# A change to a kernel

A Trainium2 kernel in Tile. Each change is traced through the code before it is run; then its result is given, and at the end why.

## The inputs

From the reference program:

~~~python
D_MODEL = 1024
BATCH = 1
SEQ = 512
DEPTH = 1
EPS = 1e-6
A_HEAD_DIM = 64
A_HEADS_PER_GROUP = 4
A_GROUPS = ((128, 1), (512, 4), (2048, 16))
A_HEADS = A_HEADS_PER_GROUP * len(A_GROUPS)
A_WIDTH = A_HEADS * A_HEAD_DIM
A_OUT = A_HEADS_PER_GROUP * A_HEAD_DIM
A_ROT_DIM = A_HEAD_DIM // 4
A_ROPE_THETA = 500000.0
B_HEADS = 8
B_NOPE = 64
B_ROPE = 32
B_QK = B_NOPE + B_ROPE
B_V = 64
B_Q_RANK = 512
B_KV_RANK = 256
B_ROPE_THETA = 10000.0
B_BLOCK = 128
B_OUT = B_HEADS * B_V
D_FF = 4 * D_MODEL
IN_A = 3 * A_WIDTH
IN_B = B_Q_RANK + B_KV_RANK + B_ROPE
IN_G = 2 * D_MODEL
IN_TOTAL = IN_A + IN_B + IN_G
CHUNK = 64
Q_BLOCK = 128
NEG_BIG = -1e30
EXP_CLIP = 60.0
D_MIX = D_MODEL
N_MIXERS = 4
GROUP_W = D_MIX // N_MIXERS
S5_CH = 16
S5_GROUPS = GROUP_W // S5_CH
S5_STATE = 64
S5_DT_MIN = 1e-3
S5_DT_MAX = 1e-1
HG_HEADS = 4
HG_DH = GROUP_W // HG_HEADS
FOX_HEADS = 4
FOX_DH = GROUP_W // FOX_HEADS
ML_HEADS = 4
ML_DH = GROUP_W // ML_HEADS
ML_CONV = 4
F32 = jnp.float32
def setup_inputs(seed=0):
    out = dict(first_inputs(seed))
    for name, value in second_inputs(seed + 1).items():
        if name != "x":
            out[name + "_2"] = value
    return out
def setup_inputs(seed=0):
    import zlib
    import numpy as np
    out = dict(_drawn_inputs(seed))
    spreads = {}
    factors = {'b_gate': 7.981,
     's5_lambda_re_2': 64.0,
     's5_c_re_2': 2.726,
     'mix_gain_2': 5.301,
     'ln_mix_pre_2': 3.481,
     'ln_mix_post_2': 4.694,
     'ln_ffn_pre_2': 4.369,
     'ln_ffn_post_2': 22.994,
     's5_b_re_2': 2.791,
     's5_b_im_2': 2.947,
     's5_c_im_2': 5.696}
    for name, (base, spread) in spreads.items():
        noise = np.random.default_rng([zlib.crc32(name.encode()), seed]).standard_normal(out[name].shape)
        drawn = base * np.exp(spread * noise) if base else spread * noise
        out[name] = jnp.asarray(drawn.astype(out[name].dtype))
    for name, factor in factors.items():
        out[name] = (out[name] * factor).astype(out[name].dtype)
    return out
~~~

## The kernel

This version passes the check below. Parts that the changes do not touch are left out, as marked.

~~~python
import math
from contextlib import ExitStack, contextmanager
import numpy as np
import concourse.bass as bass
import concourse.tile as tile
from concourse import mybir
from concourse._compat import with_exitstack
F32 = mybir.dt.float32
F32R = mybir.dt.float32r
BF16 = mybir.dt.bfloat16
U32 = mybir.dt.uint32
I32 = mybir.dt.int32
AF = mybir.ActivationFunctionType
OP = mybir.AluOpType
AX = mybir.AxisListType
D = 1024
T = 512
KD = D // 128
EPS = 1e-6
NEG = -1e30
# ... lines 21 to 24 left out
def _units():
# ... lines 26 to 29 left out
    for g in range(3):
        for nm in ("q", "k", "v"):
# ... lines 32 to 34 left out
            for h, (k0, n) in enumerate(TMK[len(c)]):
                u[f"A{nm}{g}", h] = ("w_in", rows(k0, n), c)
# ... lines 37 to 54 left out
    for m in range(8):
        for g, n in enumerate(FF1):
            u["ff2", m, g] = ("w_ff2", rows(sum(FF1[:g]), n), list(range(128 * m, 128 * m + 128)))
    for nm, c0 in (("s5u", 0), ("hq", 256), ("hf", 512), ("fq", 1280), ("fk", 1536), ("mq", 2052), ("mk", 2308)):
        for m in range(2):
            u[nm, m] = ("w_in_2", rows(0, 8), list(range(c0 + 128 * m, c0 + 128 * m + 128)))
    for nm, c0 in (("hi", 768), ("hg", 1024), ("fv", 1792), ("mv", 2564), ("mo", 2820)):
# ... lines 62 to 64 left out
        for h, (k0, n) in enumerate(TMK[len(c)]):
# ... lines 66 to 71 left out
    for m in range(8):
        for g, n in enumerate(FF2):
# ... lines 74 to 91 left out
def _perm(g):
    n = np.arange(T)
# ... lines 94 to 96 left out
def _rope(tok, theta, rot):
    half = rot // 2
    f = np.float32
    inv = f(theta) ** (-(np.arange(half, dtype=f) * f(2.0) / f(rot)))
# ... lines 101 to 103 left out
def _consts():
# ... lines 105 to 117 left out
    ms = [np.where(o, 0.0, NEG) for o in ok]
    c["mask"] = np.concatenate(ms, 1).astype(np.float32)
# ... lines 120 to 135 left out
def _hmasks():
# ... lines 137 to 139 left out
    for L in (1, 2, 4, 8, 16, 32):
        m.append((s // (2 * L) == t // (2 * L)) & ((s // L) % 2 == 0) & ((t // L) % 2 == 1))
    return np.concatenate(m, 1).astype(np.uint32)
def pack(inp):
# ... lines 144 to 155 left out
    for k, (o, n) in PV.items():
        pv[:, o:o + n] = inp[k].reshape(n, 128).T
    xT = np.ascontiguousarray(inp["x"].reshape(T, KD, 128).transpose(2, 1, 0))
# ... lines 159 to 173 left out
    put("d", np.ascontiguousarray(inp["s5_d_2"].reshape(8, 32).T))
    put("gb", np.broadcast_to(inp["gate_bias_2"][None, :], (128, 12)))
    put("conv", inp["mlstm_conv_w_2"].reshape(4, 4, 128).transpose(2, 1, 0))
    put("wglu", inp["s5_w_glu_2"].reshape(2, 128, 256).transpose(1, 0, 2))
    return {"xT": xT, "wp": wp, "pv": pv, "cst": np.ascontiguousarray(cst), "p2": p2, "hm": _hmasks()}
@with_exitstack
def program(ctx: ExitStack, tc: tile.TileContext, A, out):
    nc = tc.nc
# ... lines 182 to 188 stand in the diff
    psum = ctx.enter_context(tc.tile_pool(name="ps", bufs=1, space=bass.MemoryType.PSUM))
    dram = ctx.enter_context(tc.tile_pool(name="scr", bufs=1, space=bass.MemoryType.DRAM))
    class CTX:
        pass
    @contextmanager
    def phase(name, **bufs):
# ... lines 195 to 199 left out
    def u(nm="u", dt=F32, tag="u"):
        if tag in GLOBAL:
            return gpool.tile([128, 512], dt, name=nm, tag=tag, bufs=GLOBAL[tag])
        return CTX.up.tile([128, 512], dt, name=nm, tag=tag, bufs=CTX.bufs[tag])
    def acc():
        return psum.tile([128, 512], F32, name="acc", tag="acc", bufs=4)
    def mps():
        return psum.tile([128, 512], F32, name="mps", tag="mps", bufs=2)
    def ops():
        return psum.tile([128, 512], F32, name="ops", tag="ops", bufs=2)
    def small(n, nm="s", bufs=8, p=128):
        return CTX.sp.tile([p, n], F32, name=nm, tag=f"s{nm}", bufs=bufs)
    pv = cp.tile([128, NPV], F32, name="pv")
    nc.scalar.dma_start(out=pv, in_=A["pv"])
# ... lines 214 to 223 left out
    def wload(keys, pieces=1, between=None, eng=DVE):
        tiles = []
        for key in keys:
            _, r, c = UNITS[key]
            n = len(r) * len(c)
            new = lambda nm, dt, bufs: wpool.tile([128, 1024], dt, name=nm, tag=nm, bufs=bufs)[:, 0:n]
            tiles.append((new("wraw", F32, WB[0]), new("whi", F32R, WB[1]), new("wlo", F32R, WB[1]),
                          UOFF[key], n, len(r)))
        for p in range(pieces):
            cut = lambda n: slice(p * n // pieces, (p + 1) * n // pieces)
            for raw, hi, lo, o, n, nk in tiles:
                nc.sync.dma_start(out=raw[:, cut(n)],
                                  in_=A["wp"][o:o + 128 * n].rearrange("(p n) -> p n", p=128)[:, cut(n)])
# ... lines 237 to 244 left out
    def wunit(*key):
        return wload([key[0] if len(key) == 1 else key])[0]
    def ktiles(units, col=0, n=128):
        return [(hi[:, k, col:col + n], lo[:, k, col:col + n]) for hi, lo in units for k in range(hi.shape[1])]
    def wtile(keys, eng=DVE):
        return ktiles([wload([key], eng=eng)[0] for key in keys])
    def wrows(nm, n, eng=DVE):
        return ktiles([wload([(nm, h)], eng=eng)[0] for h in range(len(TMK[n]))], 0, n)
    def mm3(ps, w, x, first, last):
        PE.matmul(ps, lhsT=w[0], rhs=x[0], start=first, stop=False)
        PE.matmul(ps, lhsT=w[0], rhs=x[1], start=False, stop=False)
        PE.matmul(ps, lhsT=w[1], rhs=x[0], start=False, stop=last)
# ... lines 257 to 265 left out
    def last_pe():
        return next(i for i in reversed(nc.cur_bb.bb.instructions) if i.engine == mybir.EngineType.PE)
    ALL = slice(0, T)
    HALF = (slice(0, 256), slice(256, 512))
    def lin(ps, w, xs, ts=ALL, ks=None):
        n = len(xs)
        for k in ks or range(n):
            mm3(ps, w[k], (xs[k][0][:, ts], xs[k][1][:, ts]), k == 0, k == n - 1)
    def lin_fm(xs, keys, eng=DVE):
        ps = acc()
        lin(ps, wtile(keys, eng), xs)
        return ps
    @contextmanager
    def in_order(engine):
        ins = nc.cur_bb.bb.instructions
        mark = ins[-1]
        yield
        start = next(k for k in reversed(range(len(ins))) if ins[k] is mark) + 1
        prev = None
        for i in [i for i in ins[start:] if i.engine == engine]:
            if prev is not None:
                tc.add_manual_dep(i, prev.name, mybir.DependencyInfo(
                    mybir.DependencyClass.NoSync, mybir.DependencyReason.DATA), reason="in order")
            prev = i
    def woven(steps, hooks):
        with in_order(mybir.EngineType.PE):
            for i, st in enumerate(steps):
                st()
                if i + 1 in hooks:
                    hooks[i + 1]()
            for i in sorted(hooks):
                if i > len(steps):
                    hooks[i]()
    def layer(ms, keys, xs, sink, first=0, carry=None, last=0, post=None, nxt=None, ahead=(), late=None):
        n = len(xs)
        head, body, tail = ms[:first], ms[first:len(ms) - last], ms[len(ms) - last:]
# ... lines 302 to 327 stand in the diff
            if i < len(ahead):
# ... lines 329 to 335 stand in the diff
            pss = {m: acc() for m in tail}
            for m in tail:
                lin(pss[m][:, HALF[0]], ws[m], xs, HALF[0])
                sink(m, pss[m][:, HALF[0]], HALF[0])
            woven([mm(pss[m][:, HALF[1]], ws[m], k, HALF[1]) for m in tail for k in range(n)],
                  {3: lambda: post.sums(HALF[0]), 13: lambda: post.spread(HALF[0])})
            for m in tail:
                sink(m, pss[m][:, HALF[1]], HALF[1])
            post.apply(HALF[0], nxt)
    class Fill:
        def __init__(self, lag=1):
            self.plan, self.later = [], [None] * lag
        def __call__(self, n=1):
            for _ in range(n):
                f = None
                while self.plan:
                    f = next(self.plan[0], 0)
# ... lines 353 to 355 left out
                    self.plan.pop(0)
# ... lines 357 to 360 left out
    def lin_tm(ps, xs, pick, w, c0, n):
        K = len(xs)
        for k in range(K):
            wh, wl = w[k]
            xh, xl = pick(xs[k][0]), pick(xs[k][1])
            mm3(ps, (xh, xl), (wh[:, c0:c0 + n], wl[:, c0:c0 + n]), k == 0, k == K - 1)
    class SumSq:
        def __init__(self):
            self.t, self.seen, self.extra = None, set(), {}
        def add(self, src, ts=ALL, eng=None, keep=False):
# ... lines 371 to 373 left out
            if n == (0, T):
                if not self.seen:
                    self.seen = {(h.start, h.stop) for h in HALF}
                    ACT.activation(self.t, src, AF.Square)
                else:
                    for h in HALF:
# ... lines 380 to 390 left out
        def sums(self, picks=None, ts=ALL):
            ps = mps()
            if picks is None:
                parts = []
                for h in HALF:
                    if ts.start <= h.start < ts.stop:
                        for t in (0, 128):
                            parts.append([self.t[:, h.start + t:h.start + t + 128]] +
                                         [e[:, t:t + 128] for e in self.extra.get(h.start, ())])
            else:
                parts = [[p(self.t)] for p in picks]
            for i, p in enumerate(parts):
                for n, a in enumerate(p):
                    PE.matmul(ps[0:a.shape[1], i:i + 1], lhsT=a, rhs=ones[:, 0:1], start=(n == 0),
                              stop=(n == len(p) - 1))
            return ps[:, 0:len(parts)]
# ... lines 407 to 411 left out
        DVE.tensor_scalar(t.bitcast(I32), xh.bitcast(I32), 1, None, op0=OP.logical_shift_right)
# ... lines 413 to 418 left out
    def spread(r, n=4):
        ps = mps()
        for i in range(n):
            PE.matmul(ps[:, 128 * i:128 * i + 128], lhsT=r[:, i:i + 1].to_broadcast([128, 128]), rhs=ident,
                      start=True, stop=True)
        return ps
    class Post:
        def __init__(self, gk, old, new, pre=None):
            self.gk, self.old, self.new, self.pre, self.ss = gk, old, new, pre, SumSq()
            self.ys = [u("y", tag="h") for _ in range(8)]
        def sink(self, m, ps, ts, part=None):
            y = self.ys[m][:, ts]
            if part is None:
                ACT.copy(y, ps)
            else:
                DVE.tensor_tensor(y, ps, part, op=OP.add)
            self.ss.add(ps if part is None else y, ts, POOL, keep=(m == 7))
        def sums(self, ts):
            j0, n = ts.start // 128, (ts.stop - ts.start) // 128
            self.r = r = cp.tile([128, 4], F32, name="rpost", tag="rpost", bufs=4)[:, 0:n]
            sums = self.ss.sums(ts=ts)
            if self.pre is None:
                rsq(r, sums, D)
            else:
                p = self.pre[:, j0:j0 + n]
                q = cp.tile([128, 4], F32, name="rpost2", tag="rpost2", bufs=2)[:, 0:n]
                DVE.tensor_tensor(q, p, p, op=OP.mult)
                DVE.tensor_tensor(q, q, sums, op=OP.mult)
                rsq(r, q, D)
                DVE.tensor_tensor(r, r, p, op=OP.mult)
        def spread(self, ts):
            self.R = spread(self.r, 2)[:, 0:256]
        def apply(self, ts, nxt):
            ys = [y[:, ts] for y in self.ys]
            hs = []
            for m in (0, 4):
                h = gpool.tile([128, 4, 256], F32, name="hr", tag="hr", bufs=2)
                nc.sync.dma_start(out=h, in_=self.old[:, m:m + 4, ts])
                hs += [h[:, i] for i in range(4)]
            with in_order(mybir.EngineType.DVE):
                for m in range(10):
                    if m < 8:
                        DVE.tensor_tensor(ys[m], ys[m], self.R, op=OP.mult)
                    if 1 <= m < 9:
                        DVE.scalar_tensor_tensor(ys[m - 1], ys[m - 1], pvc(self.gk, m - 1), hs[m - 1],
                                                 op0=OP.mult, op1=OP.add)
                        if nxt is not None:
                            nxt.high(self.ys[m - 1], m - 1, ts)
                        else:
                            nc.sync.dma_start(out=self.new[:, m - 1, ts], in_=ys[m - 1])
                    if m >= 2 and nxt is not None:
                        nxt.low(self.ys[m - 2], m - 2, ts)
            if nxt is not None and ts.start:
                for m in range(8):
                    nc.sync.dma_start(out=self.new[:, m, :], in_=self.ys[m])
    class Pre:
        def __init__(self, gk):
            self.gk, self.ss = gk, SumSq()
            self.xs = [(u("xh", F32R, tag="xs"), u("xl", F32R, tag="xs")) for _ in range(KD)]
            self.r = cp.tile([128, 4], F32, name=f"r_{gk}")
            self.R = None
        def high(self, h, k, ts):
            ACT.activation(self.xs[k][0][:, ts], h[:, ts], AF.Copy, scale=pvc(self.gk, k))
            self.ss.add(h[:, ts], ts, POOL, keep=(k >= 6))
        def low(self, h, k, ts):
            hi, lo = self.xs[k]
            DVE.scalar_tensor_tensor(lo[:, ts], h[:, ts], pvc(self.gk, k), hi.bitcast(F32)[:, ts],
                                     op0=OP.mult, op1=OP.subtract)
        def rows(self):
            self.R = u("R")
        def sums(self, ts):
            rsq(self.r[:, ts.start // 128:ts.stop // 128], self.ss.sums(ts=ts), D)
        def spread(self, ts):
            ACT.copy(self.R[:, ts], spread(self.r[:, ts.start // 128:ts.stop // 128], 2)[:, 0:256])
    def rope(X, tab, rot, eng):
        m, h = X.shape[0:2]
        half = rot // 2
# ... lines 496 to 500 left out
        eng.tensor_tensor(t2[:, :, 0:half], X[:, :, half:rot], b(tab[:, rot:rot + half]), op=OP.mult)
        eng.tensor_tensor(t2[:, :, half:rot], X[:, :, 0:half], b(tab[:, rot + half:2 * rot]), op=OP.mult)
        eng.tensor_tensor(X, t1, t2, op=OP.add)
    def tokpick(g, j):
        if g == 0:
            return lambda a: a[:, 128 * j:128 * j + 128]
        return lambda a: a[:, j:T:4]
    def mix1(new):
# ... lines 509 to 514 left out
        xs = []
        ssx = SumSq()
        def inputs(p):
            for k in (2 * p, 2 * p + 1):
                nc.sync.dma_start(out=H[k], in_=A["xT"][:, k, :])
                xs.append(split(H[k], pvc("norm_mix_pre", k), tag="xs", nm="x"))
        NZ = 3
        ws = [ktiles([w]) for w in wload([("Bz", m) for m in range(NZ)], 4, inputs)]
        nc.sync.dma_start(out=cst, in_=A["cst"][:, 0:nr])
        nc.sync.dma_start(out=ropes, in_=A["cst"][:, nr:nm_])
        nc.gpsimd.dma_start(out=maskb, in_=A["cst"][:, nm_:nm_ + 768])
        POOL.tensor_copy(identb, ident)
        zp = [acc() for _ in range(NZ)]
        for k in range(KD):
            for m in range(NZ):
                mm3(zp[m], ws[m][k], xs[k], k == 0, k == KD - 1)
# ... lines 531 to 539 left out
        for m in range(NZ, 6):
            zsink(m, lin_fm(xs, [("Bz", m)]))
        def shpick(b):
            lo, hi = max(128 * b - 64, 0), min(128 * b + 64, T)
            return lambda a: a[:, lo:hi]
        picks = [tokpick(g, j) for g in range(2) for j in range(4)] + [shpick(b) for b in range(5)]
        rps = ssx.sums(picks)
# ... lines 547 to 550 left out
        RX = u("RX")
        ACT.copy(RX, spread(r_tm))
# ... lines 553 to 565 left out
        with in_order(mybir.EngineType.PE):
            gates, OA, OB = mixers1(xs, zs, r_tm, rho, RX, rp, maskb, shpick)
        mix = []
        for m in range(8):
# ... lines 570 to 573 left out
            pa, pb = acc(), acc()
# ... lines 575 to 579 left out
            POOL.tensor_tensor(ta, ta, tb, op=OP.add)
            mix.append(split(ta, 0.5, tag="g", nm="mx"))
        po = Post("norm_mix_post", A["xT"], new)
        pre = Pre("norm_mlp_pre")
        layer(list(range(8)), lambda m: [("out", m)], mix, po.sink, last=TAIL, post=po, nxt=pre)
        return po, pre
    def mixers1(xs, zs, r_tm, rho, RX, rp, maskb, shpick):
        fill = Fill(2)
        scr = dram.tile([3, T, 8], F32, name="scr")
        kpeT = u("kpeT")[0:32]
        QKV = {g: {} for g in range(3)}
        def proj_v(g):
# ... lines 592 to 594 left out
            for j in range(5 if g == 0 else 4):
                ps = acc()
                m = 64 if g == 0 and j in (0, 4) else 128
                lin_tm(ps[0:m, 0:n], xs, shpick(j) if g == 0 else tokpick(g, j), us, 0, n)
# ... lines 599 to 605 left out
                if g == 0:
                    kp = small(32, "kp", 3)
                    ACT.activation(kp[0:m], ps[0:m, 256:288], AF.Copy, scale=r_tm[0:m, rc:rc + 1])
                    rope(kp[0:m, None, :], rp("ropeS", j, 64)[0:m], 32, POOL)
# ... lines 610 to 614 left out
        def proj_qk(g, nm):
            us = wrows(f"A{nm}{g}", 256)
            res = QKV[g][nm] = [u(f"{nm}T", tag="g"), u(f"{nm}T", tag="g")]
            tps = {}
            for j in range(4):
                ps = acc()
                lin_tm(ps[:, 0:256], xs, tokpick(g, j), us, 0, 256)
# ... lines 622 to 625 left out
                rope(t.rearrange("p (h d) -> p h d", h=4)[:, :, 0:16], rp("ropeA", 4 * (g > 0) + j, 32), 16, POOL)
# ... lines 627 to 647 left out
        def rows_b():
            DVE.tensor_scalar(rq, rho[:, 0:4], sB, None, op0=OP.mult)
            ACT.copy(RK, spread(rho[:, 4:8]))
        def proj_qr():
            us = ktiles([wunit("uqr")], 0, 256)
            for j in range(4):
                ps = acc()
# ... lines 655 to 670 left out
        def proj_vb():
            us = ktiles([wunit("uv")], 0, 512)
            for j in range(4):
                ps = acc()
# ... lines 675 to 677 left out
        def proj_pair(p):
            w = wtile([("uq", p)])
            ps = acc()
# ... lines 681 to 687 left out
            w = wtile([("uk", p)])
            ps = acc()
# ... lines 690 to 698 left out
        class ItemA:
# ... lines 700 to 705 left out
            def blocks(self, j):
                if self.g:
                    return [(128 * j, 128, j)]
                lo, hi = max(128 * j - 64, 0), min(128 * j + 192, T)
# ... lines 710 to 713 left out
            def scores(self):
# ... lines 715 to 717 left out
                S, self.P = acc(), u("P")
                Sv, Pv = (self.view(x, 1)[:, :, :, 0, 0:W] for x in (S, self.P))
                for jj, j in enumerate(self.js):
# ... lines 721 to 729 left out
                for jj, j in enumerate(self.js):
# ... lines 731 to 737 left out
            def turn(self):
# ... lines 739 to 741 left out
                for jj, j in enumerate(self.js):
                    for a in range(2):
                        for b, (c0, w, _) in enumerate(self.blocks(j)):
# ... lines 745 to 749 left out
                else:
                    for b, (c0, w, _) in enumerate(self.blocks(self.j0)):
                        cpy(PTv[0:w, 0, :, b], tpv[0:w, 0, :, b])
            def out(self):
                g, jp, e = self.g, self.j0 // 2, self.e
                if (g, jp) not in pos:
                    pos[g, jp] = ops()
                po = pos[g, jp].rearrange("p (j h d) -> p j h d", j=2, h=4)
                PTv = self.view(self.PT, self.nb)
                for jj, j in enumerate(self.js):
                    for a in range(2):
                        h = 2 * a + e
                        for b, (c0, w, v) in enumerate(self.blocks(j)):
# ... lines 763 to 767 left out
        def weights_a():
# ... lines 769 to 771 left out
            for o, pat in enumerate(("(i p) e -> p i e", "(p i) e -> p i e")):
# ... lines 773 to 788 left out
            for (g, jp), o in OG.items():
                x = 4 * (g > 0) + 2 * jp
                ov = o.rearrange("p (j h d) -> p j h d", j=2, h=4)
                POOL.tensor_tensor(ov, ov, w[:, x:x + 2, g, :, None].to_broadcast([128, 2, 4, 64]), op=OP.mult)
        OA = []
        def combine_a():
            for a in range(2):
                ps = acc()
                for g in range(3):
                    for j in range(4):
                        dst = ps[:, 128 * j:128 * j + 128] if g == 0 else ps[:, j:T:4]
# ... lines 800 to 803 left out
        class ItemB:
            def __init__(self, p, i, e):
                self.p, self.i, self.e = p, i, e
            def scores(self):
# ... lines 808 to 810 left out
                S = acc()
# ... lines 812 to 824 left out
            def out(self):
                p, i, e = self.p, self.i, self.e
                if i == 0 and e == 0:
                    pos["b", p] = ops()
# ... lines 829 to 847 left out
        def gate(m, tag):
            w, ps = wtile([("G", m)]), acc()
            lin(ps, w, xs, ks=range(0, 4))
            yield
            lin(ps, w, xs, ks=range(4, 8))
            gt = gates[m] = u("gt", tag=tag)
            DVE.tensor_tensor(gt, ps, RX, op=OP.mult)
# ... lines 855 to 862 left out
        for g in range(3):
            fill.plan.extend([proj_v(g), proj_qk(g, "q"), proj_qk(g, "k")])
        fill.plan.extend([mixed([proj_qr(), proj_vb()], (0, 0, 1, 0, 1, 0, 1, 1)), proj_pair(0)] + [gate(m, "g") for m in order[0:2]])
# ... lines 866 to 875 left out
        for n in range(len(items) + 4):
            if n < len(items):
                if n >= 16 and (n - 16) % 8 == 0:
                    p = (n - 16) // 8
                    if p < 3:
                        fill.plan.append(proj_pair(p + 1))
                    else:
                        fill.plan.extend(gate(m, "z") for m in order[2:14])
# ... lines 884 to 902 left out
        fill.plan.extend(gate(m, "g") for m in order[14:16])
        while fill.plan:
            fill()
        return gates, OA, OB
    def groups(sizes, tiles, xs, sink, carry, down, hid, post, nxt, between=()):
# ... lines 908 to 910 left out
        for g, n in enumerate(sizes):
            ms = list(range(n0, n0 + n))
            todo = [x for m in ms[lead:] for x in tiles(m)]
            layer(todo, lambda key: [key], xs, sink, first=0 if g else HEAD, carry=carry)
            lead = 1 if g + 1 < len(sizes) else 0
            layer([x for m in range(n0 + n, n0 + n + lead) for x in tiles(m)], lambda key: [key], xs, sink)
# ... lines 917 to 919 left out
            layer(list(range(8)), lambda m: [down(m, g)], [hid[m] for m in ms],
                  lambda m, ps, ts: part(g, last, m, ps, ts), last=TAIL if last else 0, post=post, nxt=nxt)
            n0 += n
    def add_part(po):
        def sink(g, last, m, ps, ts):
            y = po.ys[m][:, ts]
            if g == 0:
                ACT.copy(y, ps)
            elif not last:
                DVE.tensor_tensor(y, ps, y, op=OP.add)
            else:
                po.sink(m, ps, ts, part=y)
        return sink
    def ffn1(carry, old, new, between):
        r2 = cp.tile([128, 4], F32, name="r2f")
        pre = carry[1]
        hid = {}
        def sink(key, ps, ts):
            m = key[1]
            if m not in hid:
                hid[m] = u("hidh", F32R, tag="hid"), u("hidl", F32R, tag="hid")
            hi, lo = (t[:, ts] for t in hid[m])
            a = u("relu")[:, ts]
            ACT.activation(a, ps, AF.Relu)
            ACT.activation(hi, a, AF.Square)
            POOL.tensor_tensor(a, a, a, op=OP.mult)
            DVE.tensor_tensor(lo, a, hi.bitcast(F32), op=OP.subtract)
        def stats():
            DVE.tensor_scalar(r2, pre.ss.sums(), 1.0 / D, EPS, op0=OP.mult, op1=OP.add)
# ... lines 949 to 952 left out
        groups(FF1, lambda m: [("ff1", m)], pre.xs, sink, carry, lambda m, g: ("ff2", m, g), hid, po, nxt,
               [stats] + between[1:])
        return po, nxt
    def cmul(re, im, ar, ai, br, bi, t, eng=POOL):
# ... lines 957 to 962 left out
    class S5:
        def scalars(self):
            n5 = P2OFF["gb"][0]
            self.p2 = p2 = CTX.cp.tile([128, n5], F32, name="p2")
            nc.scalar.dma_start(out=p2, in_=A["p2"][:, 0:n5])
# ... lines 968 to 1032 left out
        def maps(self, hb):
# ... lines 1034 to 1038 left out
            for t in VP + CP + [C0]:
                POOL.memset(t, 0.0)
            def pad(dst, i, src, neg=False):
                d = dst.rearrange("p (b i e q) -> p b i e q", b=4, i=4, e=2)
                for e in range(2):
                    r = slice(64 * e, 64 * e + 64)
                    POOL.tensor_scalar(d[r, :, i, e, :], src[r], -1.0 if neg else 1.0, 0.0, op0=OP.mult, op1=OP.add)
# ... lines 1046 to 1088 left out
            POOL.memset(self.TM[hb], 0.0)
# ... lines 1090 to 1093 left out
        def tables(self):
            f = lambda t: t.rearrange("p (b c) -> p b c", b=4)
            cur = self.ph[1]
            for hb in range(2):
                self.RH[hb] = u("rh", tag="g")
                for c in range(2):
                    self.CT[c][hb] = u("ct", tag="g")
                    POOL.memset(f(self.CT[c][hb])[:, :, 0:1], 1.0 - c)
                DVE.tensor_copy(f(self.RH[hb]), self.rho4[:, 4 * hb:4 * hb + 4, None].to_broadcast([128, 4, 128]))
                POOL.memset(f(self.RH[hb])[:, :, 0:1], 0.0)
            other = (self.nx(), self.nx())
            ts = [u("s5u", tag="s5") for _ in range(2)]
# ... lines 1106 to 1115 left out
    def mix2(carry, old, new, s5):
        o2, ow = P2OFF["gb"][0], P2OFF["wglu"][0]
        p2, wglu = CTX.cp.tile([128, ow - o2], F32, name="p2b"), u("wglu")
        nc.gpsimd.dma_start(out=p2, in_=A["p2"][:, o2:ow])
        nc.gpsimd.dma_start(out=wglu, in_=A["p2"][:, ow:ow + 512])
        causal = CTX.cp.tile([128, 128], BF16, name="causal")
        nc.gpsimd.dma_start(out=causal, in_=A["cst"][:, nm_ + 768:nm_ + 896])
        hm = u("hm", U32)[:, 0:448]
        nc.gpsimd.dma_start(out=hm, in_=A["hm"])
        one256 = CTX.cp.tile([128, 256], F32, name="one256")
        POOL.memset(one256, 1.0)
        def pc(k):
            o, n = P2OFF[k]
            return p2[:, o - o2:o - o2 + n]
        pre = carry[1]
        pre.rows()
        xs, rt, RX = pre.xs, pre.r, pre.R
        first = {}
        def first_sink(key, ps, ts):
# ... lines 1135 to 1141 stand in the diff
            Y, NC, ahead = mixers2(xs, rt, rh, RX, first, s5, p2, pc, wglu, causal, hm, one256)
        po, nxt = Post("ln_mix_post_2", old, new), Pre("ln_ffn_pre_2")
        layer(list(range(8)), lambda m: [("out2", m)], Y, po.sink, ahead=ahead, late=lambda: NC.end(1),
              last=TAIL, post=po, nxt=nxt)
        return po, nxt
    def mixers2(xs, rt, rh, RX, first, s5, p2, pc, wglu, causal, hm, one256):
        def fm(nm, m, sink, eng=DVE):
            w, ps = wtile([(nm, m)], eng), acc()
            lin(ps, w, xs, ks=range(0, 4))
            yield
            lin(ps, w, xs, ks=range(4, 8))
            sink(m, ps)
            yield
        def tm(nm, sink, n=256, eng=DVE):
            us = wrows(nm, n, eng)
            for j in range(4):
                ps = acc()
                lin_tm(ps[:, 0:n], xs, tokpick(0, j), us, 0, n)
                sink(j, ps)
                yield
        fill = Fill()
        plan = fill.plan
# ... lines 1164 to 1169 left out
        def two(nm, tag="u"):
# ... lines 1171 to 1174 left out
        ACTE = mybir.EngineType.Activation
        mark = last(ACTE)
        UB = []
        for mt in range(2):
            UB.append(u("ub", tag="h"))
            for b in range(4):
                for i in range(4):
                    (ACT.copy if i % 2 else DVE.tensor_copy)(f4(UB[mt])[32 * i:32 * i + 32, b, :],
                                                             first["s5u", mt][32 * b:32 * b + 32, i:T:4])
        def s5_in(hb):
            v = []
            for c in range(2):
                ps = ops()
# ... lines 1188 to 1197 left out
            POOL.tensor_tensor(t[0], t[0], t[1], op=OP.add)
            POOL.tensor_tensor(t[2], t[2], t[3], op=OP.subtract)
# ... lines 1200 to 1206 left out
            for x in X:
                POOL.memset(f4(x)[:, :, 0:1], 0.0)
            POOL.tensor_tensor(f4(X[0])[:, :, 1:128], f4(t[0])[:, :, 0:127], f4(t[2])[:, :, 0:127], op=OP.subtract)
            POOL.tensor_tensor(f4(X[1])[:, :, 1:128], f4(t[1])[:, :, 0:127], f4(t[3])[:, :, 0:127], op=OP.add)
            return X
        gf = []
        def s5_out(hb, X):
            ps = ops()
# ... lines 1215 to 1220 left out
            for b in range(4):
                for i in range(4):
                    ACT.activation(gf[hb][32 * b:32 * b + 32, i:T:4],
                                   ps[32 * i:32 * i + 32, 128 * b:128 * b + 128], AF.Gelu_apprx_tanh)
        ya, ssa = [], SumSq()
        def s5_glu():
            wg = wglu.rearrange("p (k n) -> p k n", k=2)
            for m in range(2):
                ps = ops()
# ... lines 1230 to 1236 left out
        def s5_norm():
            r = small(4, "r5", 1)
            rsq(r, ssa.sums(), 4 * 256)
            return r
        def s5_end(r):
            RA = spread(r)
# ... lines 1243 to 1249 left out
        def lower_bounds():
            lbt = CTX.cp.tile([128, 6], F32, name="lbt")
            lg = pvc("hgrn_lb_logits_2", 0, 2)
            DVE.tensor_tensor(lbt[:, 0:2], lg, lg, op=OP.subtract)
            ACT.activation(lbt[:, 0:2], lbt[:, 0:2], AF.Exp)
            DVE.reciprocal(lbt[:, 2:4], lbt[:, 0:2])
            DVE.tensor_tensor(lbt[:, 0:2], lbt[:, 0:2], lbt[:, 2:4], op=OP.mult)
            DVE.tensor_tensor(lbt[:, 2:4], lbt[:, 0:2], lbt[:, 0:2], op=OP.subtract)
            DVE.tensor_scalar(lbt[:, 2:4], lbt[:, 2:4], 0.0, None, op0=OP.max)
# ... lines 1259 to 1264 stand in the diff
            ACT.activation(l1, z, AF.Abs)
            ACT.activation(l1, l1, AF.Exp, scale=-1.0)
            ACT.activation(l1, l1, AF.Ln, bias=1.0)
            DVE.tensor_scalar(w, z, -1.0, 60.0, op0=OP.mult, op1=OP.min)
            ACT.activation(w, w, AF.Exp)
            ACT.activation(w, w, AF.Ln, scale=lb[:, m:m + 1], bias=1.0)
            POOL.tensor_tensor(w, w, l1, op=OP.subtract)
# ... lines 1272 to 1275 left out
            hk[m] = l1
            hf[m] = w
        def hscan(m, seg):
            b = u("hb")
            for t0 in range(0, T, seg):
                DVE.tensor_tensor_scan(b[:, t0:t0 + seg], one256[:, 0:seg], hf[m][:, t0:t0 + seg], 0.0,
                                       op0=OP.mult, op1=OP.add)
            return b
        def coarse(m):
            b64[m] = hscan(m, 64)
            for L in (256, 128, 64):
                n = T // (2 * L)
                v4 = lambda a: a.rearrange("p (n s l) -> p n s l", n=n, s=2)
                b = b64[m] if L == 64 else hscan(m, L)
                E = u("hE", tag="h") if L == 64 else b
                b4, e4 = v4(b), v4(E)
                end = CTX.sp.tile([128, 4], F32, name="end", tag="end", bufs=3)[:, 0:n]
                DVE.tensor_copy(end, b4[:, :, 0, L - 1])
                POOL.tensor_tensor(e4[:, :, 0], b4[:, :, 0], end[:, :, None].to_broadcast([128, n, L]),
                                   op=OP.subtract)
# ... lines 1296 to 1301 stand in the diff
            ACT.activation(HV[j], ps[:, 0:256], AF.Copy, scale=rt[:, j:j + 1])
            DVE.scalar_tensor_tensor(G[:, j, :], ps[:, 256:268], rt[:, j:j + 1], pc("gb"), op0=OP.mult, op1=OP.add)
        LS2 = CTX.cp.tile([128, 4, 12], F32, name="LS2")
        CB = CTX.cp.tile([128, 4, 8], F32, name="CB")
        EM = CTX.cp.tile([128, 4, 4], F32, name="EM")
        def gates_log():
            LS = CTX.cp.tile([128, 4, 12], F32, name="LS")
# ... lines 1309 to 1312 left out
        def gates_1():
# ... lines 1314 to 1319 left out
            POOL.memset(FC, 0.0)
# ... lines 1321 to 1335 left out
                PE.transpose(cps[0:4, 128 * i:128 * i + 128], CB[:, i, 0:4], ident)
            cs, cm = u("cs")[0:4], u("cm")[0:4]
            ACT.copy(cs, cps[0:4])
            DVE.tensor_tensor_scan(cm, cs, cs, 0.0, op0=OP.max, op1=OP.max)
            return cm
        def gates_3(cm):
            cmt = mps()
# ... lines 1343 to 1358 stand in the diff
                a, b = two("sg", "h")
                SGt.extend(a)
                SG.extend(b)
            th = u("hth")[:, 0:256]
            ACT.activation(th, ps[:, 0:256], AF.Tanh, scale=rh[:, j:j + 1])
            DVE.scalar_tensor_tensor(SG[j], th, 1.0, ps[:, 0:256], op0=OP.add, op1=OP.mult)
        def conv(half, lst):
            def sink(m, ps):
                z, y = u("cz", tag="g"), u("cy", tag="g")
                DVE.tensor_tensor(z, ps, RX, op=OP.mult)
                cw = lambda i: pc("conv")[:, 4 * (2 * half + m) + i:4 * (2 * half + m) + i + 1]
                ACT.activation(y, z, AF.Copy, scale=cw(3))
                for d in range(1, 4):
                    DVE.scalar_tensor_tensor(y[:, d:T], z[:, 0:T - d], cw(3 - d), y[:, d:T], op0=OP.mult, op1=OP.add)
                ACT.activation(z, y, AF.Tanh, scale=0.5)
                DVE.scalar_tensor_tensor(y, z, 1.0, y, op0=OP.add, op1=OP.mult)
                lst.append(y)
            return sink
        mq, mk = [], []
        MV = [CTX.sp.tile([128, 4, 65], F32, name="mv", tag="mv", bufs=4) for _ in range(4)]
        def mv_sink(j, ps):
            POOL.memset(MV[j][:, :, 64:65], 1.0)
# ... lines 1381 to 1383 left out
        def mo_sink(j, ps):
            if not SO:
                a, b = two("so")
                SOt.extend(a)
                SO.extend(b)
            ACT.activation(SO[j], ps[:, 0:256], AF.Tanh, scale=rh[:, j:j + 1])
        fqk = {}
        def fox_sink(nm):
            r1, r2, sg, sc = {"fq": (64, 96, 1.0, 0.125), "fk": (96, 64, -1.0, 1.0)}[nm]
            def sink(m, ps):
                for e in range(2):
                    h = 2 * m + e
                    rr = slice(64 * e, 64 * e + 64)
                    t = u("f" + nm, tag="g")
                    POOL.memset(t[64:97], 0.0)
                    DVE.scalar_tensor_tensor(t[0:64], ps[rr], sc, RX[rr], op0=OP.mult, op1=OP.mult)
                    ACT.activation(t[r1:r1 + 1], Frow[32 * h:32 * h + 1], AF.Copy, scale=sg)
                    POOL.memset(t[r2:r2 + 1], 1.0)
                    fqk[nm, h] = t
            return sink
        FV = []
        def fv_sink(j, ps):
            if not FV:
                FV.extend(two("fvv", "g")[1])
# ... lines 1408 to 1413 left out
        def s256_scores():
            ts = {}
            for e in range(2):
                rr = slice(64 * e, 64 * e + 64)
                for s in range(2):
                    ps = acc()
                    for m in range(2):
                        PE.matmul(ps[:, 256 * m:256 * m + 256], lhsT=EX[256, m][rr, 128 * s:128 * s + 128],
                                  rhs=EX[256, m][rr, 256:512], start=True, stop=True)
# ... lines 1423 to 1432 left out
        def s128_scores():
            ts = []
            for e in range(2):
                rr = slice(64 * e, 64 * e + 64)
                ps = acc()
                for m in range(2):
                    for n in range(2):
                        PE.matmul(ps[:, 256 * m + 128 * n:256 * m + 128 * n + 128],
                                  lhsT=EX[128, m][rr, 256 * n:256 * n + 128],
                                  rhs=EX[128, m][rr, 256 * n + 128:256 * n + 256], start=True, stop=True)
# ... lines 1443 to 1453 left out
        def s64_scores():
            for e in range(2):
                rr = slice(64 * e, 64 * e + 64)
                ps = acc()
                for m in range(2):
                    for j in range(4):
                        PE.matmul(ps[0:64, 256 * m + 64 * j:256 * m + 64 * j + 64],
                                  lhsT=EX[64, m][rr, 128 * j:128 * j + 64],
                                  rhs=EX[64, m][rr, 128 * j + 64:128 * j + 128], start=True, stop=True)
# ... lines 1463 to 1467 left out
        def diag_mm(ops_, mask):
            for e in range(2):
                rr = slice(64 * e, 64 * e + 64)
                ps = acc()
# ... lines 1472 to 1484 left out
        def level(L):
            o_ = []
            for m in range(2):
                n = T // (2 * L)
                E = u("hE", tag="h")
                v3 = lambda a: a.rearrange("p (n l) -> p n l", n=n)
                v4 = lambda a: a.rearrange("p (n s l) -> p n s l", n=n, s=2)
                ref = v4(b64[m])[:, :, 0, L - 1:L].to_broadcast([128, n, 2 * L])
                POOL.tensor_tensor(v3(E), v3(b64[m]), ref, op=OP.subtract)
                e4 = v4(E)
                ACT.activation(e4[:, :, 0], e4[:, :, 0], AF.Exp, scale=-1.0)
                ACT.activation(e4[:, :, 1], e4[:, :, 1], AF.Exp)
                DVE.tensor_tensor(e4[:, :, 0], e4[:, :, 0], v4(hk[m])[:, :, 0], op=OP.mult)
                DVE.tensor_tensor(e4[:, :, 1], e4[:, :, 1], v4(hq[m])[:, :, 1], op=OP.mult)
                o_.append((E, E))
            return o_
        class Headnorm:
# ... lines 1502 to 1519 left out
            def end(self, i):
# ... lines 1521 to 1525 left out
                for a in range(2):
                    g = pvc("mix_gain_2", self.gi + a)
                    hi, lo = (x[:, HALF[i]] for x in self.res[a])
# ... lines 1529 to 1537 left out
        def d_scores(h, ncm, blocks, ST):
            m, e = h // 2, h % 2
            rr = slice(64 * e, 64 * e + 64)
            for i in blocks:
                t0, n = 128 * i, T - 128 * i
                ps = acc()
                PE.matmul(ps[:, 0:n], lhsT=mk[m][rr, t0:t0 + 128], rhs=mq[m][rr, t0:T], start=True, stop=True)
                E = u("mE", tag="h" if i % 2 else "u")
# ... lines 1546 to 1548 left out
                if n > 128:
                    ACT.activation(E[:, 128:n], ncm[:, t0 + 128:T], AF.Exp, bias=c)
                DVE.scalar_tensor_tensor(E[:, 0:n], ps[:, 0:n], 0.125 * 0.25, E[:, 0:n], op0=OP.mult, op1=OP.mult)
                POOL.affine_select(out=E[:, 0:128], in_=E[:, 0:128], pattern=[[1, 128]], compare_op=OP.is_ge,
# ... lines 1553 to 1570 left out
        def c_scores(i, h, P, fl):
# ... lines 1572 to 1574 left out
            S = acc()
# ... lines 1576 to 1589 left out
        def c_out(i, h, PT, po):
            if h == 0:
                po[i] = ops()
            for kt in range(i + 1):
                PE.matmul(po[i][:, 64 * h:64 * h + 64], lhsT=PT[i, h][:, 128 * kt:128 * kt + 128],
                          rhs=FV[kt][:, 64 * h:64 * h + 64], start=(kt == 0), stop=(kt == i))
        def c_end(i, po, fl, FOj):
            DVE.reciprocal(fl[i], fl[i])
            DVE.tensor_tensor(FOj[i].rearrange("p (h d) -> p h d", h=4),
# ... lines 1599 to 1605 stand in the diff
        plan.extend([fm("fq", m, fox_sink("fq")) for m in range(2)] + [fm("fk", m, fox_sink("fk")) for m in range(2)])
        plan.append(tm("fv", fv_sink))
        fill(2)
        X0 = s5_in(0)
        with tc.issue_after(mark):
            sets = nc.scalar.preload_act_table_set("natural_log_exp_and_others")
        with tc.issue_after(sets.ins):
# ... lines 1613 to 1637 left out
        po = [ops(), ops()]
# ... lines 1639 to 1652 left out
        diag_mm([(hk[m], hq[m]) for m in range(2)], 0)
        for li, L in enumerate((1, 2, 4, 8, 16, 32)):
            fill(2 if li < 2 else 1)
            diag_mm(level(L), li + 1)
# ... lines 1657 to 1675 left out
        half = CTX.cp.tile([128, 4], F32, name="half")
        POOL.memset(half, 0.5)
        ncm = d_rows(0)
        fill(1)
        for n in range(5):
# ... lines 1681 to 1689 left out
            if n:
                if n % 2:
                    dpo = [ops(), ops()]
# ... lines 1693 to 1697 left out
        ND = Headnorm(MO, lambda o, i: DVE.scalar_tensor_tensor(o, SOt[i], 1.0, o, op0=OP.add, op1=OP.mult),
                      half, 6, "yd")
        ND.part(0)
        ND.part(1)
        while len(plan) > 1:
# ... lines 1703 to 1707 left out
        def out_ahead(m):
            w, ps = wtile([("out2", m)]), acc()
# ... lines 1710 to 1715 left out
        for n in range(len(items) + 4):
            if n < len(items):
                c_scores(*items[n], P, cfl)
            elif n == len(items):
                plan.extend(out_ahead(m) for m in range(4))
# ... lines 1721 to 1735 left out
        while plan:
            fill(1)
        return Y, NC, ahead
    def ffn2(carry, old, new):
        pre = carry[1]
        pre.rows()
        R = pre.R
        hid, sil = {}, {}
        def sink(key, ps, ts):
            nm, m = key
            if nm == "gate":
                if m not in sil:
                    sil[m] = u("sil")
                a = sil[m][:, ts]
                DVE.tensor_tensor(a, ps, R[:, ts], op=OP.mult)
                ACT.activation(a, a, AF.Silu)
                return
            if m not in hid:
                hid[m] = u("hidh", F32R, tag="g"), u("hidl", F32R, tag="g")
            hi, lo = (t[:, ts] for t in hid[m])
            a = sil[m][:, ts]
            DVE.tensor_tensor(a, a, ps, op=OP.mult)
            ACT.copy(hi, a)
            DVE.tensor_tensor(lo, a, hi.bitcast(F32), op=OP.subtract)
        po = Post("ln_ffn_post_2", old, new, pre.r)
        groups(FF2, lambda m: [("gate", m), ("up", m)], pre.xs, sink, carry, lambda m, g: ("down", m, g), hid, po, None)
        po.sums(HALF[1])
        po.spread(HALF[1])
        po.apply(HALF[1], None)
    hd = [dram.tile([128, KD, T], F32, name=f"hd{i}") for i in range(3)]
    with phase("m1", u=9, z=12):
        carry = mix1(hd[0])
    s5 = S5()
    with phase("f1", u=3, hid=14, s5=6):
        carry = ffn1(carry, hd[0], hd[1], [s5.scalars, lambda: s5.maps(0), lambda: s5.maps(1), s5.tables])
    with phase("m2", u=19):
        carry = mix2(carry, hd[1], hd[2], s5)
    with phase("f2", u=6):
        ffn2(carry, hd[2], out)
def kernel(**inputs):
# ... lines 1776 to 1781 left out
    o = nc.dram_tensor("out_0_dram", (128, KD, T), F32, kind="ExternalOutput").ap()
# ... lines 1783 to 1786 left out
    return np.ascontiguousarray(got.transpose(2, 1, 0).reshape(1, T, D))
~~~

## The check

Each version is built for the chip and then run in the instruction-level simulator with its race detector on. The run must end, and the outputs must be finite and agree with the reference within bounds. A version can fail by a data race, a semaphore race, a deadlock, NaN or inf, wrong values, a read of memory that it has not written, or a refusal by the build. The simulator fills memory that was never written with NaN and refuses most reads of bytes that still belong to an earlier tile. Tile gives a tile its slot at its first write; tiles of one tag take their slots in the order in which the code first writes them, while other ready work may be reordered; a deadlock over slots is found when the kernel is built.

## Change 1, to the kernel above

~~~diff
--- before.py
+++ after.py
@@ -182,7 +182,7 @@
     PE, ACT, DVE, POOL = nc.tensor, nc.scalar, nc.vector, nc.gpsimd
     GLOBAL = {"xs": 16, "h": 8, "g": 18}
     WB = (3, 5)
-    HEAD, TAIL = 3, 4
+    HEAD, TAIL = 6, 3
     cp = ctx.enter_context(tc.tile_pool(name="cst", bufs=1))
     wpool = ctx.enter_context(tc.tile_pool(name="w", bufs=1))
     gpool = ctx.enter_context(tc.tile_pool(name="glob", bufs=1))
@@ -302,26 +302,37 @@
         mm = lambda ps, w, k, ts: lambda: mm3(ps, w[k], (xs[k][0][:, ts], xs[k][1][:, ts]), k == 0, k == n - 1)
         if head:
             before, pre = carry
-            ws = {m: wtile(keys(m), POOL) for m in head}
-            pss = {m: acc() for m in head}
-            for h, ts in enumerate(HALF):
-                hooks = {6: lambda: before.sums(HALF[1]), 23: lambda: before.spread(HALF[1])}
-                if h:
-                    hooks = {3: lambda: pre.sums(HALF[0]), 13: lambda: pre.spread(HALF[0])} if pre.R else {}
-                woven([mm(pss[m][:, ts], ws[m], k, ts) for k in range(n) for m in head], hooks)
-                if not h:
-                    before.apply(HALF[1], pre)
-                if h or not pre.R:
-                    for m in head:
-                        sink(m, pss[m][:, HALF[0 if pre.R else h]], HALF[0 if pre.R else h])
-            if pre.R:
-                ps, w = ops(), wtile(keys(body[0]), POOL)
-                woven([mm(ps, w, k, ALL) for k in range(n)],
-                      {3: lambda: pre.sums(HALF[1]), 7: lambda: pre.spread(HALF[1])})
-                for m in head:
-                    sink(m, pss[m][:, HALF[1]], HALF[1])
-                sink(body[0], ps, ALL)
-                body = body[1:]
+            A, B = head[:len(head) // 2], head[len(head) // 2:]
+            half = lambda m, i: ((ops if i > 3 else acc)()[:, 0:256])
+            with in_order(mybir.EngineType.PE):
+                ps, ws = {}, {}
+                def run(ms, h, fresh, steps, hooks):
+                    for m in ms:
+                        if fresh:
+                            ws[m] = wtile(keys(m), POOL)
+                        ps[m, h] = half(m, head.index(m) if h == 0 else 0)
+                    for i, (k, m) in enumerate(steps):
+                        mm(ps[m, h], ws[m], k, HALF[h])()
+                        if i + 1 in hooks:
+                            hooks[i + 1]()
+                def sinks(ms, h):
+                    for m in ms:
+                        sink(m, ps[m, h], HALF[h])
+                by_k = lambda ms: [(k, m) for k in range(n) for m in ms]
+                by_m = lambda ms: [(k, m) for m in ms for k in range(n)]
+                run(A, 0, True, by_k(A), {2: lambda: before.sums(HALF[1]), 20: lambda: before.spread(HALF[1])})
+                before.apply(HALF[1], pre)
+                if not pre.R:
+                    sinks(A, 0)
+                run(B, 0, True, by_m(B), {3: lambda: pre.sums(HALF[0]), 13: lambda: pre.spread(HALF[0])}
+                    if pre.R else {})
+                sinks(A + B if pre.R else B, 0)
+                run(B, 1, False, by_k(B), {})
+                if not pre.R:
+                    sinks(B, 1)
+                run(A, 1, True, by_m(A), {3: lambda: pre.sums(HALF[1]), 13: lambda: pre.spread(HALF[1])}
+                    if pre.R else {})
+                sinks(B + A if pre.R else A, 1)
         if late is not None:
             late()
         for i, m in enumerate(body):
@@ -329,7 +340,7 @@
                 ps, w = ahead[i]
                 lin(ps, w, xs, ks=range(n - 2, n))
             else:
-                ps = lin_fm(xs, keys(m), POOL if head and i < 2 else DVE)
+                ps = lin_fm(xs, keys(m))
             sink(m, ps, ALL)
         if tail:
             ws = {m: wtile(keys(m)) for m in tail}
@@ -1135,7 +1146,8 @@
             if key not in first:
                 first[key] = u(key[0])
             DVE.tensor_tensor(first[key][:, ts], ps, RX[:, ts], op=OP.mult)
-        layer([("s5u", 0), ("s5u", 1), ("hf", 0), ("hf", 1)], lambda key: [key], xs, first_sink, first=3, carry=carry)
+        layer([(nm, m) for nm in ("s5u", "hf", "hq") for m in range(2)], lambda key: [key], xs, first_sink,
+              first=HEAD, carry=carry)
         rh = CTX.cp.tile([128, 4], F32, name="rh2")
         DVE.tensor_scalar(rh, rt, 0.5, None, op0=OP.mult)
         with in_order(mybir.EngineType.PE):
@@ -1259,6 +1271,7 @@
             DVE.tensor_scalar(lbt[:, 4:6], lbt[:, 2:4], -1.0, 1.0, op0=OP.mult, op1=OP.add)
             return lbt[:, 2:4], lbt[:, 4:6]
         hk, hf, b64, EX = [None] * 2, [None] * 2, [None] * 2, {}
+        hq = [first["hq", m] for m in range(2)]
         def decay(m):
             z = first["hf", m]
             l1, w = u("hl1"), u("hw")
@@ -1296,6 +1309,8 @@
                 ACT.activation(e4[:, :, 0], e4[:, :, 0], AF.Exp, scale=-1.0)
                 ACT.activation(e4[:, :, 1], b4[:, :, 1], AF.Exp)
                 EX[L, m] = E
+                DVE.tensor_tensor(e4[:, :, 0], e4[:, :, 0], v4(hk[m])[:, :, 0], op=OP.mult)
+                DVE.tensor_tensor(e4[:, :, 1], e4[:, :, 1], v4(hq[m])[:, :, 1], op=OP.mult)
         G = CTX.cp.tile([128, 4, 12], F32, name="G")
         _, HV = two("hv", "g")
         def hi_sink(j, ps):
@@ -1343,16 +1358,6 @@
             for i in range(4):
                 PE.transpose(cmt[:, 4 * i:4 * i + 4], cm[:, 128 * i:128 * i + 128], ident[0:4, 0:4])
             DVE.tensor_tensor(EM, cmt[:, 0:16].rearrange("p (i h) -> p i h", i=4), CB[:, :, 4:8], op=OP.add)
-        hq = [None, None]
-        def hq_sink(m, ps):
-            hq[m] = u("hq")
-            DVE.tensor_tensor(hq[m], ps, RX, op=OP.mult)
-            for L in (256, 128, 64):
-                n = T // (2 * L)
-                e4 = EX[L, m].rearrange("p (n s l) -> p n s l", n=n, s=2)
-                v4 = lambda a: a.rearrange("p (n s l) -> p n s l", n=n, s=2)
-                DVE.tensor_tensor(e4[:, :, 0], e4[:, :, 0], v4(hk[m])[:, :, 0], op=OP.mult)
-                DVE.tensor_tensor(e4[:, :, 1], e4[:, :, 1], v4(hq[m])[:, :, 1], op=OP.mult)
         SG, SGt = [], []
         def hg_sink(j, ps):
             if not SG:
@@ -1599,7 +1604,6 @@
                               po[i][:, 0:256].rearrange("p (h d) -> p h d", h=4),
                               fl[i][:, :, None].to_broadcast([128, 4, 64]), op=OP.mult)
         plan.append(tm("hi", hi_sink, 268, POOL))
-        plan.extend(fm("hq", m, hq_sink, POOL) for m in range(2))
         plan.append(tm("hg", hg_sink, 256, POOL))
         plan.extend([fm("mq", m, conv(0, mq)) for m in range(2)] + [fm("mk", m, conv(1, mk)) for m in range(2)])
         plan.extend([tm("mv", mv_sink), tm("mo", mo_sink)])
~~~

### Trace

1. Inventory of the diff, in order.
- `HEAD, TAIL = 6, 3`: head and tail sizes. The tail holds three "acc" banks and three weight pairs.
- Head block of `layer`: heads split into A (first three) and B (last three). PSUM becomes 256-column views of "acc" (4 banks) or "ops" (2). A's weights are loaded twice (tags whi/wlo, 5 slots; wraw, 3). One `in_order` on PE spans everything.
- Body loop: the engine argument is dropped, so DVE is the default.
- `mix2`: six first keys, adding ("hq", 0) and ("hq", 1), with two more tiles of tag "u".
- `hq` is taken from `first`; the EX products move from `hq_sink` into `coarse`; `hq_sink` and its two plan entries go.

2. Constants. `UNITS` has "hq" for m 0 and 1, with the same 8 x 128 shape as "s5u" and "hf". With HEAD 6 and six keys in `mix2`, body is empty and A = s5u0, s5u1, hf0, while B = hf1, hq0, hq1. The removed code used `body[0]`; the new code does not, so the empty body is harmless.

3. Weight slots, tag whi, 5 slots. `run(A, 0, True, ...)` takes slots 1 to 3. B takes 4, 5, and then B2 needs slot 1. A0's first copy is last read in `run(A, 0)`, which is earlier in the PE chain, so slot 1 frees. In `run(A, 1, True, ...)` the reload takes slots 2 and 3 (dead since run A,0), and then slot 4, last read in `run(B, 1)`, which also comes before it. No weight wait points forward. wraw frees as the split reads it; the split lines are left out but belong to each tile's own load.

4. PSUM, half 0, with `pre.R` set (`pre.rows()` is called in `mix2` before `layer`). `half(m, head.index(m) if h == 0 else 0)` gives indices 0 to 3 an acc and 4 and 5 an ops. That is 4 acc and 2 ops, all live at once because A's sinks are deferred. `pre.sums(HALF[0])` and `pre.spread(HALF[0])` use "mps", as do those of `before`. `sinks(A + B, 0)` follows the half 0 spread, so RX[:, 0:256] is written. Four acc and two ops fit exactly, and half 0 closes.

5. Does `before.apply(HALF[1], pre)` complete in time? `run(A, 0)` has 24 steps. `before.sums` is at 2 and `before.spread` at 20, both on PE before the apply in trace order. A's half 0 matmuls read xs columns 0:256 only, written by the earlier apply in the previous layer's tail. The half 1 runs come after the apply. This order is sound.

6. PSUM, half 1, with `pre.R` set. The second argument of `half` is 0 for every m, so all six tiles are tag "acc".
- `run(B, 1, False, by_k(B), {})`: B0', B1' and B2' take the banks freed by the half 0 sinks. Three of four are held.
- `if not pre.R: sinks(B, 1)` is skipped, so nothing reads these three yet.
- `run(A, 1, True, by_m(A), {3: ..., 13: ...})`: by_m with n = 8 gives steps 1 to 8 to A0', 9 to 16 to A1' and 17 to 24 to A2'.

7. Walking `run(A, 1)` by hand. Steps 1 to 3 write A0' into the fourth bank. The hook at 3 runs `pre.sums(HALF[1])` into an mps bank. Steps 4 to 8 finish A0'. Step 9 is the first write of A1', the fifth live "acc" tile of four. Who can free a bank? Each of B0', B1', B2' is released only after its sink, in `sinks(B + A if pre.R else A, 1)`; A0' is likewise unsunk.

8. Could the sink of B0' be scheduled before step 9, since DVE is another engine? `first_sink` does `DVE.tensor_tensor(first[key][:, ts], ps, RX[:, ts], op=OP.mult)` with ts = 256:512. RX[:, 256:512] is written by `ACT.copy(self.R[:, ts], spread(...))`, whose PE matmuls belong to the hook at 13, after step 13, which is A1' with k = 4. The whole block is under `with in_order(mybir.EngineType.PE)`, which adds an edge from each PE instruction to the one before. The spread therefore cannot move in front of step 9. The chain is: A1' first write -> bank of B0' -> sink of B0' -> RX half 1 -> spread -> PE order -> A1' first write. It is a closed cycle. The "ops" banks are free by then but belong to another tag, so they do not help.

9. Is the cycle avoided elsewhere? In phase f1 `pre.R` is None: B's half 1 sinks precede `run(A, 1)`, using relu and no R, so banks flow there. Half 0 is also fine there, since A is sunk before B. Only m2 and f2 have R, and m2 is met first at build.

10. The f2 head has a second fault. Its keys run gate0, up0, gate1 | up1, gate2, up2. `sinks(B + A, 1)` sinks up1 first, reading `sil[1][:, 256:512]`, which gate1 (in A) only writes later in the trace. This would be a read of unwritten columns, provided the kernel were built. It also relies on the first FF2 group holding at least three m, which is on a left-out line.

11. The EX move: `coarse` now reads `hk[m]` and `hq[m]`. `hq = [first["hq", m] ...]` is written by the layer before `mixers2`. `hk[m]` is set in `decay`; the call order of decay and coarse is left out, yet `coarse` already needs `hf[m]`, which `decay` sets on the line after `hk[m]`. All products are DVE on SBUF operands of equal shapes [128, n, L]. `v4` is defined inside the same loop. At L = 64, E is a "h" tile whose two halves are written by ACT before the products. `level` reads the same `hq`. This part closes.

12. Tail with TAIL = 3: 24 steps of half 1, hooks 3 and 13 within range, and three acc of four. Body tiles come before the tail and cause no trouble.

13. Weighing. The bank cycle in m2 is certain on every schedule, because each link is a data dependence, a slot count or an explicit PE edge. It would be found when slots are allocated at build. The unwritten `sil` columns in f2 would only show in a simulated run, so they rank second. The forecast is a deadlock over the "acc" slots.

Verdict before the run: it deadlocks (chance of passing: 4 in 100).

### Result

The version deadlocked.

~~~text
DeadlockException: Deadlock detected!
Tile hr_11567 (needed by I-11568, InstDMACopy from kernel.py::467) is waiting for a slot of tag 'hr' (without tag= or offset=, a tile's tag is its name) of pool 'glob' (bufs=2); all of that tag's slots are held by hr_11373, hr_11375.
Tile acc_8423 (needed by I-8476, InstMatmult from kernel.py::254) is waiting for a slot of tag 'acc' (without tag= or offset=, a tile's tag is its name) of pool 'ps' (bufs=4); all of that tag's slots are held by acc_8335, acc_8336, acc_8337, acc_8416.
Tile whi_8893 (needed by I-8896, InstTensorCopy from kernel.py::241) is waiting for a slot of tag 'whi' (without tag= or offset=, a tile's tag is its name) of pool 'w' (bufs=5); all of that tag's slots are held by whi_8418, whi_8425, whi_8585, whi_8591, whi_8597.
Tile wraw_9104 (needed by I-9107, InstDMACopy from kernel.py::235) is waiting for a slot of tag 'wraw' (without tag= or offset=, a tile's tag is its name) of pool 'w' (bufs=3); all of that tag's slots are held by wraw_8892, wraw_8898, wraw_9034.
If the tiles on a line above must be live at the same time, raise bufs= for their tag or give some of them another tag.
  line 1787, in kernel: with tile.TileContext(nc, schedule_with_timeline_sim=True) as tc:
~~~

## Trying a fix

Steps 7 and 8 found it: acc_8423 is A1', whose first write I-8476 is step 9, and acc_8335, acc_8336, acc_8337, acc_8416 are B0', B1', B2', A0'. Half 1 needs the two "ops" banks too. Step 10's sink order needs mending as well.

~~~diff
--- before.py
+++ after.py
@@ -311,5 +311,5 @@
                         if fresh:
                             ws[m] = wtile(keys(m), POOL)
-                        ps[m, h] = half(m, head.index(m) if h == 0 else 0)
+                        ps[m, h] = half(m, (B + A if h else head).index(m))
                     for i, (k, m) in enumerate(steps):
                         mm(ps[m, h], ws[m], k, HALF[h])()
@@ -333,5 +333,5 @@
                 run(A, 1, True, by_m(A), {3: lambda: pre.sums(HALF[1]), 13: lambda: pre.spread(HALF[1])}
                     if pre.R else {})
-                sinks(B + A if pre.R else A, 1)
+                sinks(head if pre.R else A, 1)
         if late is not None:
             late()
~~~

Half 1 now holds four "acc" and two "ops" banks, all freed by half 0 sinks that need only the half 0 spread, so PE reaches the half 1 spread. Head order lets gate1 write sil[1] before up1 reads it. The remaining risk is tag "u" in m2, where 19 slots now hold both hq tiles from the start, and left-out lines of decay, coarse and FF2 could hide another slot fault. Chance of passing: 77 in 100.

The patched version passed the check.

The run confirms that both hunks together build and give right values in simulation; the patched version was not run on a chip. The patch cures the fault for the check, adds no explicit order edge, and gives up no part of the change, only the two idle "ops" banks in half 1. No run tested the `sinks(head ...)` hunk alone, so it is not proven. Where the forecast names left-out lines, it guesses; the pass shows no slot fault there.

## Why change 1 failed

The rule that decides the case is that a tile waits for a slot of its tag at its first write. It comes from the check's text, and the cycle comes from the code.

Before the change, `pss = {m: acc() for m in head}` gave each of the three heads one whole bank, and half 1 wrote other columns of that same bank. The statistics of half 1 ran inside the matmuls of `body[0]`, which had an `ops()` bank of its own. With `pre.R` set, no new "acc" slot was therefore needed before the spread of half 1.

On a chip. The build stops while the instructions are being ordered, so no program exists and nothing reaches a chip.

The trace in hindsight. Steps 6 to 8 decided it, and they hold: the deferred sinks of half 1, the count of live "acc" tiles, and the hook at 13 behind step 9. Step 10's second fault, up1 reading `sil[1]` before gate1 writes half 1, was not run. It follows from `sinks(B + A ...)` given f2's head keys, whose starting `lead` is on left-out lines. The patched version lacks it, because `sinks(head if pre.R else A, 1)` puts gate1 before up1. Steps 3 and 11 rest partly on left-out lines: the weight split and the call order of `decay` and `coarse`. The deadlock left both unsettled; the patched version keeps that code and passed. Step 12 is too broad in its count: a tail of three has 24 half 1 steps only where the layer has eight inputs. In f1 the 14 slots of tag "hid" hold at most seven pairs, so that tail has at most 21 steps. This does not touch the cause, which lies in the head block; in the tail, `woven` also runs a hook whose number lies past the last step.

To carry over. When consumers of several PSUM tiles are deferred behind a statistic computed on the same ordered engine, count the live tiles per tag at each first write before that statistic's matmul, separately for each half and each branch. When deferred sinks are regrouped, also check that a sink that reads another sink's result still comes after it.
